# Macaron transformer layer with dilated and sparse attention over 256 tokens

A Trainium2 kernel in raw Bass, and a series of changes to it. Each change is traced through the code, then its result is given.

The kernel runs a half-weighted feed-forward network, an attention block with 6 dilated and 10 sparse heads, and a second half-weighted network, each followed by a normalization of `resid`. Weights stream through a four-slot `stage`; the scalar engine rounds each block into `w_hi`, the vector engine stores the remainder in `w_lo`, and the tensor engine sums three products per pair into bank pairs A and B. The gate sums, the `compress` products and some transposes share `bank[7]`. Every engine is its own program, ordered only by counting semaphores such as `lo_ready`, `block_used`, `c_used` and `hid_copied`. Five of these counters receive one increment at the start, so a wait can name "one more than the work done so far".

## The inputs

The reference program's inputs, by name, type and shape:

~~~text
x: float32 [1, 256, 2048]
positions: int32 [1, 256]
ln1_g: float32 [1, 2048]
ln1_b: float32 [1, 2048]
ffn1_w1: float32 [1, 2048, 5632]
ffn1_w3: float32 [1, 2048, 5632]
ffn1_w2: float32 [1, 5632, 2048]
w_in: float32 [1, 2048, 5150]
gate_b: float32 [1, 30]
cmp_pe: float32 [1, 2, 32, 128]
cmp_w1: float32 [1, 2, 4096, 256]
cmp_b1: float32 [1, 2, 256]
cmp_w2: float32 [1, 2, 256, 128]
cmp_b2: float32 [1, 2, 128]
w_out: float32 [1, 2048, 2048]
ln2_g: float32 [1, 2048]
ln2_b: float32 [1, 2048]
ffn2_w1: float32 [1, 2048, 5632]
ffn2_w3: float32 [1, 2048, 5632]
ffn2_w2: float32 [1, 5632, 2048]
ln3_g: float32 [1, 2048]
ln3_b: float32 [1, 2048]
~~~

## The kernel

This version passes the check below. Parts that the changes do not touch are left out, as marked.

~~~python
from contextlib import ExitStack
import concourse.bass as bass
from concourse import mybir
F32 = mybir.dt.float32
F32R = mybir.dt.float32r
I32 = mybir.dt.int32
ALU = mybir.AluOpType
ACT = mybir.ActivationFunctionType
AX = mybir.AxisListType
P = 128
SEQ = 256
NT = SEQ // P
DM = 2048
KT = DM // P
DFF = 5632
FT = DFF // P
HD = 128
N_DIL = 6
N_NSA = 10
KV_GROUPS = 2
NSA_GROUP = N_NSA // KV_GROUPS
N_BRANCH = 3
N_GATE = N_NSA * N_BRANCH
CMP_BLOCK = 32
CMP_STRIDE = 16
CMP_HIDDEN = 256
N_CMP = (SEQ - CMP_BLOCK) // CMP_STRIDE + 1
ROWS_CMP = KV_GROUPS * N_CMP
IN_COLS = 5150
GATE_COL = IN_COLS - N_GATE
SCALE = float(HD) ** -0.5
ALPHA = 2.0 ** 0.25
EPS = 1e-5
BK = 4
BN = 512
STAGES = 4
SPLITS = 2
UP_COLS = BN // 2
UP_CHUNKS = DFF // UP_COLS
UP_F = UP_COLS // P
DOWN_CHUNKS = DM // BN
PROJ_CHUNKS = 10
OUT_CHUNKS = DM // BN
DOWN_K = [4] * 8 + [3] * 4
DOWN_BLOCKS = len(DOWN_K)
assert sum(DOWN_K) == FT and DOWN_BLOCKS % STAGES == 0 and KT // BK == STAGES
Q_UP1 = 0
Q_DOWN1 = Q_UP1 + UP_CHUNKS
Q_PROJ = Q_DOWN1 + DOWN_CHUNKS * DOWN_BLOCKS // STAGES
Q_OUT = Q_PROJ + PROJ_CHUNKS
Q_UP2 = Q_OUT + OUT_CHUNKS
Q_DOWN2 = Q_UP2 + UP_CHUNKS
Q_END = Q_DOWN2 + DOWN_CHUNKS * DOWN_BLOCKS // STAGES
PROJ_FROM = [3584, 4096, 4608, 2048, 2560, 3072, 0, 512, 1024, 1536]
COL_KC, COL_VC, COL_KS, COL_VS, COL_KW, COL_VW = range(0, 1536, 256)
COL_VA_TAIL, COL_QN, COL_QA, COL_KA, COL_VA = 1536, 1792, 3072, 3840, 4608
PROJ_COLS = PROJ_CHUNKS * BN
ROPE_RUNS = [(1, COL_KS, 2), (2, COL_KW, 2), (3, COL_QN, 2), (4, 2048, 4), (5, 2560, 4),
             (6, 3072, 4), (7, 3584, 4), (8, 4096, 4)]
TURNED = [COL_KS, COL_KS + HD, COL_KW, COL_KW + HD] + list(range(COL_QN, COL_VA, HD))
T_KS, T_KW, T_QN, T_QA, T_KA = 0, 2, 4, 14, 20
CMP_K = 8
CMP_BLOCKS = 2 * CMP_BLOCK // CMP_K
TWO_PI_1, TWO_PI_2 = 6.28125, 0.0019350051879882812
TWO_PI_3 = 6.283185307179586 - TWO_PI_1 - TWO_PI_2
PI = 3.1415925
MAGIC = 12582912.0
UNITS = [(h, t, "dil") for h in range(N_DIL) for t in range(NT)]
UNITS += [(N_DIL + h, t, b) for h in range(N_NSA) for t in range(NT) for b in ("slc", "win")]
NU = len(UNITS)
HEAD_LAST = {h: max(u for u in range(NU) if UNITS[u][0] == h) for h in range(N_DIL + N_NSA)}
LAG_TURN, LAG_PV = 3, 4
E_RING = 4
STEP_CMP_OUT, STEP_CMP_TURN, STEP_CMP_SCORE = 1, 5, 7
def layer(nc, x, positions, ln1_g, ln1_b, ffn1_w1, ffn1_w3, ffn1_w2, w_in, gate_b, cmp_pe, cmp_w1,
# ... lines 76 to 78 left out
    def at(name, shape, dt, offset):
        return nc.alloc_sbuf_tensor_at(name, shape, dt, offset=base + offset)
# ... lines 81 to 88 left out
    HT = o
# ... lines 90 to 99 left out
    SMALL = o
# ... lines 101 to 137 left out
    FREE = o
# ... lines 139 to 152 left out
    rt = at("rt", [P, 2, 2, 2, HD // 2], F32, o)
    hid_part = at("hid_part", [P, CMP_BLOCKS, 2, ROWS_CMP], F32, o + 2048)
    o += 4096
    assert o <= HT + 2 * FT * SEQ * 4
# ... lines 157 to 193 left out
    with ExitStack() as ctx:
        bank = [ctx.enter_context(nc.psum_tensor(f"bank{i}", [P, 512], F32)) for i in range(8)]
        def sem(name):
            return ctx.enter_context(nc.semaphore(name))
# ... lines 198 to 209 left out
        resid_step, resid_ready = sem("resid_step"), sem("resid_ready")
        silu_ready, gated_ready, hid_turned, hT_hi_ready, hT_ready = (
            sem("silu_ready"), sem("gated_ready"), sem("hid_turned"), sem("hT_hi_ready"), sem("hT_ready"))
        down_added, out_added = sem("down_added"), sem("out_added")
        proj_copied_a, proj_copied_v, wg_hi_ready, wg_ready, gate_summed, gate_biased, gates_ready = (
            sem("proj_copied_a"), sem("proj_copied_v"), sem("wg_hi_ready"), sem("wg_ready"), sem("gate_summed"), sem("gate_biased"),
            sem("gates_ready"))
        tok_turned, tok_copied, flat_step, flat_ready = (
            sem("tok_turned"), sem("tok_copied"), sem("flat_step"), sem("flat_ready"))
        c_hi_ready, c_lo_ready, c_used, hid_copied = (
            sem("c_hi_ready"), sem("c_lo_ready"), sem("c_used"), sem("hid_copied"))
        rope_step, roped = sem("rope_step"), sem("roped")
        qk_turned, qk_even, qk_odd = sem("qk_turned"), sem("qk_even"), sem("qk_odd")
# ... lines 223 to 236 left out
        def rows(w, kt, n):
            return w[kt * P:(kt + n) * P, :].rearrange("(k p) n -> p k n", p=P)
        @block.sync
        def _(sp):
            def slot_free(q, s):
                if not (isinstance(q, int) and q == 0):
                    sp.wait_ge(lo_ready, 4 * q + s - 3)
            def load_up(w1, w3, q, c):
                for s in range(STAGES):
                    slot_free(q, s)
                    for half, w in enumerate((w1, w3)):
                        sp.dma_start(stage[:, s, :, half * UP_COLS:(half + 1) * UP_COLS],
                                     rows(w, s * BK, BK)[:, :, bass.ds(c * UP_COLS, UP_COLS)]
                                     ).then_inc(stage_full[s], 16)
            def load_block(w, q, s, kt, n, col):
                slot_free(q, s)
                for a, b in ((0, 2), (2, n)):
                    sp.dma_start(stage[:, s, a:b, :], rows(w, kt + a, b - a)[:, :, bass.ds(col, BN)]
                                 ).then_inc(stage_full[s], 16)
            def load_down(w2, q0):
                with sp.Fori(0, DOWN_CHUNKS) as n:
                    for b, k in enumerate(DOWN_K):
                        load_block(w2, q0 + n * (DOWN_BLOCKS // STAGES) + b // STAGES, b % STAGES,
                                   sum(DOWN_K[:b]), k, n * BN)
# ... lines 261 to 264 left out
            load_up(ffn1_w1[0], ffn1_w3[0], 0, 0)
            with sp.Fori(1, UP_CHUNKS) as c:
                load_up(ffn1_w1[0], ffn1_w3[0], Q_UP1 + c, c)
            load_down(ffn1_w2[0], Q_DOWN1)
            for p in range(PROJ_CHUNKS):
                for s in range(STAGES):
                    load_block(w_in[0], Q_PROJ + p, s, s * BK, BK, PROJ_FROM[p])
                    if s == 1 and p >= 2:
                        cb = p - 2
                        if cb == 0:
                            sp.wait_ge(flat_ready, 2)
                        else:
                            sp.wait_ge(c_lo_ready, cb)
                        sp.dma_start(cstage[:, :, :],
                                     cmp_w1[0, cb // 4][(cb % 4) * CMP_K * P:(cb % 4 + 1) * CMP_K * P, :]
                                     .rearrange("(k p) n -> p k n", p=P)).then_inc(cstage_full, 16)
            with sp.Fori(0, OUT_CHUNKS) as n:
                for s in range(STAGES):
                    load_block(w_out[0], Q_OUT + n, s, s * BK, BK, n * BN)
            with sp.Fori(0, UP_CHUNKS) as c:
                load_up(ffn2_w1[0], ffn2_w3[0], Q_UP2 + c, c)
            load_down(ffn2_w2[0], Q_DOWN2)
# ... lines 287 to 293 left out
        def _(pe):
            def product(acc, a, b, start, stop):
                pe.matmul(acc, a[0], b[0], start=start, stop=False)
                pe.matmul(acc, a[0], b[1], start=False, stop=False)
                return pe.matmul(acc, a[1], b[0], start=False, stop=stop)
            def split_block(accs, src, q, s, kt, n, first, last):
                pe.wait_ge(lo_ready, 4 * q + s + 1)
                for k in range(n):
                    for t in range(NT):
                        col = slice(t * P, (t + 1) * P)
                        mm = product(accs[t][:, :], (src[0][:, kt + k, col], src[1][:, kt + k, col]),
                                     (w_hi[:, s % 2, k, :], w_lo[:, s % 2, k, :]),
                                     first and k == 0, last and k == n - 1)
                mm.then_inc(block_used, 1)
            xT, hT = (xT_hi, xT_lo), (hT_hi, hT_lo)
            A, B = bank[0:2], bank[2:4]
            T = bank[4]
            def turn_input(n0, src_ready):
                for j in range(KT // 2):
                    n = n0 + j
                    if j % 2 == 0:
                        src_ready(j // 2)
                    if n >= 2:
                        pe.wait_ge(in_full, n - 1)
                    for k in range(2):
                        for t in range(NT):
                            mm = pe.transpose(bank[5 + n % 2][:, k * SEQ + t * P:k * SEQ + (t + 1) * P],
                                              resid[:, t, (2 * j + k) * P:(2 * j + k + 1) * P], ident[:, :])
                    mm.then_inc(in_turned, 1)
            def turn_hidden(m):
                pe.wait_ge(gated_ready, m + 1)
                pe.wait_ge(hT_ready, m + 1)
                for f in range(UP_F):
                    for t in range(NT):
                        mm = pe.transpose(T[:, f * SEQ + t * P:f * SEQ + (t + 1) * P],
                                          gated[:, t, f * P:(f + 1) * P], ident[:, :])
                mm.then_inc(hid_turned, 1)
            def up_chunk(q, accs, m, n0=None):
                for s in range(STAGES):
                    if n0 is not None:
                        pe.wait_ge(in_ready, n0 + 2 * (s + 1))
                    split_block(accs, xT, q, s, s * BK, BK, s == 0, s == STAGES - 1)
                    if s == 0 and n0 is None:
                        turn_hidden(m - 1)
            def up(q0, m0, n0):
                up_chunk(q0, A, m0, n0)
                with pe.Fori(0, (UP_CHUNKS - 2) // 2) as i:
                    up_chunk(q0 + 1 + 2 * i, B, m0 + 1 + 2 * i)
                    up_chunk(q0 + 2 + 2 * i, A, m0 + 2 + 2 * i)
                up_chunk(q0 + UP_CHUNKS - 1, B, m0 + UP_CHUNKS - 1)
                turn_hidden(m0 + UP_CHUNKS - 1)
            def down(q0, m0, d0):
                with pe.Fori(0, DOWN_CHUNKS // 2) as i:
                    for j, accs in enumerate((A, B)):
                        if j == 1:
                            pe.wait_ge(down_added, d0 + 2 * i + 1)
                        for b, k in enumerate(DOWN_K):
                            if j == 0 and b == DOWN_BLOCKS - 1:
                                pe.wait_ge(hT_ready, m0 + UP_CHUNKS + 1)
                            split_block(accs, hT, q0 + (2 * i + j) * (DOWN_BLOCKS // STAGES) + b // STAGES,
                                        b % STAGES, sum(DOWN_K[:b]), k, b == 0, b == DOWN_BLOCKS - 1)
                    pe.wait_ge(down_added, d0 + 2 * i + 2)
            pe.sem_inc(c_used, 1)
            pe.wait_ge(ident_ready, 2)
            pe.wait_ge(vecs_loaded, 16 * 6)
            pe.transpose(bank[7][:, 0:P], vecs[:, :], ident[:, :])
            pe.transpose(bank[7][:, P:P + 4], b1rows[:, :], ident[0:4, 0:4]).then_inc(vecs_turned, 1)
            turn_input(0, lambda q: pe.wait_ge(x_loaded[q], 16))
            up(Q_UP1, 0, 0)
            down(Q_DOWN1, 0, 0)
            turn_input(8, lambda q: pe.wait_ge(z_ready, q + 1))
            def proj_chunk(p, accs, n0=None):
                for s in range(STAGES):
                    if n0 is not None:
                        pe.wait_ge(in_ready, n0 + 2 * (s + 1))
                    split_block(accs, xT, Q_PROJ + p, s, s * BK, BK, s == 0, s == STAGES - 1)
            def compress(cb):
                pe.wait_ge(c_lo_ready, cb + 1)
                pe.wait_ge(hid_copied, cb + 1)
                for half in range(2):
                    hcol = slice(half * P, (half + 1) * P)
                    acc = bank[7][:, half * 32:half * 32 + ROWS_CMP]
                    for k in range(CMP_K):
                        f = (slice(None), bass.ds(cb * CMP_K + k, 1), slice(None))
                        mm = product(acc, (c_hi[:, k, hcol], c_lo[:, k, hcol]),
                                     (flat_hi[f].rearrange("p a n -> p (a n)"),
                                      flat_lo[f].rearrange("p a n -> p (a n)")), k == 0, k == CMP_K - 1)
                mm.then_inc(c_used, 1)
            proj_chunk(0, A, 8)
            split_block(B, xT, Q_PROJ + 1, 0, 0, BK, True, False)
            pe.wait_ge(proj_copied_a, 1)
            pe.wait_ge(proj_copied_v, 1)
            for a in range(4):
# ... lines 387 to 395 left out
                    mm = product(bank[7][:, t * 32:t * 32 + N_GATE], (xT_hi[:, k, col], xT_lo[:, k, col]),
                                 (wg_hi[:, k, :], wg_lo[:, k, :]), k == 0, k == KT - 1)
            mm.then_inc(gate_summed, 1)
            split_block(B, xT, Q_PROJ + 1, 2, 2 * BK, BK, False, False)
            split_block(B, xT, Q_PROJ + 1, 3, 3 * BK, BK, False, True)
            pe.wait_ge(gate_biased, 1)
            pe.wait_ge(flat_ready, 2)
            with pe.Fori(0, (PROJ_CHUNKS - 2) // 2) as i:
                for j, accs in enumerate((A, B)):
                    pe.wait_ge(proj_copied_a, 2 * i + j + 1)
                    pe.wait_ge(proj_copied_v, 2 * i + j + 1)
                    proj_chunk(2 * i + j + 2, accs)
                    compress(2 * i + j)
            pe.wait_ge(roped, len(ROPE_RUNS))
            pe.wait_ge(hid_copied, CMP_BLOCKS + 1)
            for n in range(len(TURNED) // 2):
                if n >= 2:
                    pe.wait_ge(qk_odd if n % 2 else qk_even, n // 2)
                for a in range(2):
                    for t in range(NT):
                        col = TURNED[2 * n + a]
                        mm = pe.transpose(bank[6 + n % 2][:, a * SEQ + t * P:a * SEQ + (t + 1) * P],
                                          proj[:, t, col:col + HD], ident[:, :])
                mm.then_inc(qk_turned, 1)
            pe.wait_ge(qk_even, 7)
            pe.wait_ge(qk_odd, 6)
            pe.wait_ge(proj_copied_a, PROJ_CHUNKS)
            pe.wait_ge(proj_copied_v, PROJ_CHUNKS)
            def q_slot(h):
                return T_QA + h if h < N_DIL else T_QN + h - N_DIL
            def scores(u):
                h, t, br = UNITS[u]
                k = {"dil": T_KA + h, "slc": T_KS + (h - N_DIL) // NSA_GROUP,
                     "win": T_KW + (h - N_DIL) // NSA_GROUP}[br]
                if u >= 2:
                    pe.wait_ge(masked_ready, u - 1)
                n = (t + 1) * P
                pe.matmul(bank[u % 2][:, 0:n], qkT[:, q_slot(h), t * P:(t + 1) * P], qkT[:, k, 0:n],
                          start=True, stop=True).then_inc(scored, 1)
# ... lines 435 to 447 left out
            def values(u):
                h, t, br = UNITS[u]
                if t == 0 and br != "win" and h >= 2:
                    pe.wait_ge(mix_ready, h - 1)
                pe.wait_ge(probsT_ready, u + 1)
# ... lines 453 to 459 left out
                for k in range(t + 1):
                    mm = pe.matmul(o, proj[:, k, col:col + HD], probsT[:, u % 2, k, :],
                                   start=(br == "dil" and k == 0), stop=(br != "slc" and k == t))
                mm.then_inc(valued, 1)
            for step in range(NU + LAG_PV):
# ... lines 465 to 482 left out
                if step == STEP_CMP_SCORE:
                    pe.wait_ge(kcT_ready, 1)
                    for t in range(NT):
                        for h in range(N_NSA):
                            c = (t * N_NSA + h) * N_CMP
                            mm = pe.matmul(bank[6][:, c:c + N_CMP], qkT[:, T_QN + h, t * P:(t + 1) * P],
                                           kcT[:, h // NSA_GROUP, :], start=True, stop=True)
                    mm.then_inc(cmp_scored, 1)
                if step >= LAG_TURN and step - LAG_TURN < NU:
                    turn_probs(step - LAG_TURN)
                if step >= LAG_PV:
                    values(step - LAG_PV)
            pe.wait_ge(mix_ready, N_DIL + N_NSA)
            with pe.Fori(0, OUT_CHUNKS // 2) as i:
                for j, accs in enumerate((A, B)):
                    if j == 1:
                        pe.wait_ge(out_added, 2 * i + 1)
                    for s in range(STAGES):
                        split_block(accs, xT, Q_OUT + 2 * i + j, s, s * BK, BK, s == 0, s == STAGES - 1)
                pe.wait_ge(out_added, 2 * i + 2)
            turn_input(16, lambda q: pe.wait_ge(z_ready, 4 + q + 1))
            up(Q_UP2, UP_CHUNKS, 16)
            down(Q_DOWN2, UP_CHUNKS, DOWN_CHUNKS)
        @block.scalar
        def _(act):
            def hi(q, s):
                act.wait_ge(stage_full[s], 32 * q + 32)
                if not (isinstance(q, int) and 4 * q + s < SPLITS):
                    act.wait_ge(block_used, 4 * q + s + 1 - SPLITS)
                act.activation(w_hi[:, s % SPLITS, :, :], stage[:, s, :, :], ACT.Copy).then_inc(hi_ready, 1)
            def full_input(n0, vec):
                for j in range(KT // 2):
                    n = n0 + j
                    act.wait_ge(in_turned, n + 1)
                    if n >= 2:
                        act.wait_ge(in_ready, n - 1)
                    if vec is None:
                        act.activation(turned_f32[:, n % 2, :], bank[5 + n % 2][:, :], ACT.Copy
                                       ).then_inc(in_full, 1)
                        continue
                    for k in range(2):
                        kt = 2 * j + k
                        a = act.activation(turned_f32[:, n % 2, k * SEQ:(k + 1) * SEQ],
                                           bank[5 + n % 2][:, k * SEQ:(k + 1) * SEQ], ACT.Identity,
                                           scale=vecsT[:, vec + kt:vec + kt + 1],
                                           bias=vecsT[:, vec + KT + kt:vec + KT + kt + 1])
                    a.then_inc(in_full, 1)
            def up_step(q, accs, m, m0, turn):
                hi(q, 1)
                hi(q, 2)
                if turn:
                    act.wait_ge(hid_turned, m)
                    act.activation(hT_hi[:, bass.ds(UP_F * (m - 1 - m0), UP_F), :],
                                   bank[4][:, :].rearrange("p (f n) -> p f n", f=UP_F), ACT.Copy
                                   ).then_inc(hT_hi_ready, 1)
# ... lines 538 to 542 left out
            A, B = bank[0:2], bank[2:4]
            def up(q0, m0):
                up_step(q0, A, m0, m0, False)
                with act.Fori(0, (UP_CHUNKS - 2) // 2) as i:
                    up_step(q0 + 1 + 2 * i, B, m0 + 1 + 2 * i, m0, True)
                    up_step(q0 + 2 + 2 * i, A, m0 + 2 + 2 * i, m0, True)
                m = m0 + UP_CHUNKS - 1
                up_step(q0 + UP_CHUNKS - 1, B, m, m0, True)
                act.wait_ge(hid_turned, m + 1)
                act.activation(hT_hi[:, FT - UP_F:FT, :], bank[4][:, :].rearrange("p (f n) -> p f n", f=UP_F),
                               ACT.Copy).then_inc(hT_hi_ready, 1)
            def std_of(l):
                act.wait_ge(aggr_ready, l + 1)
                act.activation(std[:, :], mv[:, :, 1], ACT.Sqrt, bias=eps_t[:, :]).then_inc(std_ready, 1)
# ... lines 557 to 571 left out
            act.activation(sin_t[:, :, :], red[:, 0, 0:NT, :], ACT.Sin)
            act.activation(cos_t[:, :, :], red[:, 1, 0:NT, :], ACT.Sin)
            act.activation(cos_c[:, 1, :], red[:, 0, NT, :], ACT.Sin)
            act.activation(cos_c[:, 0, :], red[:, 1, NT, :], ACT.Sin).then_inc(trig_ready, 1)
            full_input(0, None)
            hi(0, 0)
            up(Q_UP1, 0)
            with act.Fori(0, DOWN_CHUNKS) as n:
                for b in range(1, DOWN_BLOCKS + 1):
                    hi(Q_DOWN1 + (DOWN_BLOCKS // STAGES) * n + b // STAGES, b % STAGES)
            std_of(0)
            full_input(8, 0)
            def compress_hi(cb):
                act.wait_ge(cstage_full, 16 * cb + 16)
                act.wait_ge(c_used, cb + 1)
                act.activation(c_hi[:, :, :], cstage[:, :, :], ACT.Copy).then_inc(c_hi_ready, 1)
            def proj_step(p, accs, cb=None):
                hi(Q_PROJ + p, 1)
                hi(Q_PROJ + p, 2)
                if cb is not None:
                    compress_hi(cb)
                hi(Q_PROJ + p, 3)
                hi(Q_PROJ + p + 1, 0)
                act.wait_ge(block_used, 4 * (Q_PROJ + p) + 4)
                act.activation(proj[:, 0, bass.ds(p * BN, BN)], accs[0][:, :], ACT.Copy
                               ).then_inc(proj_copied_a, 1)
            proj_step(0, A)
            proj_step(1, B)
            act.wait_ge(gate_biased, 1)
# ... lines 601 to 613 left out
            def exps(u):
                h, t, br = UNITS[u]
                n = (t + 1) * P
                act.wait_ge(negmax_ready, u + 1)
                if u >= E_RING:
                    act.wait_ge(probs_turned, u - E_RING + 1)
                act.activation(probs[:, u % E_RING, 0:n], masked[:, u % 2, 0:n], ACT.Exp,
                               bias=negmax[:, u:u + 1], scale=SCALE, accum_out=rowsum[:, u:u + 1]
                               ).then_inc(exp_ready, 1)
            def take_turned(u):
                h, t, br = UNITS[u]
                act.wait_ge(probs_turned, u + 1)
                if u >= 2:
                    act.wait_ge(valued, u - 1)
                if br == "slc":
                    act.activation(cprT[:, t, :], bank[2 + u % 2][0:N_CMP, 2 * P:3 * P], ACT.Copy
                                   ).then_inc(cmpT_ready, 1)
                act.activation(probsT[:, u % 2, 0:t + 1, :],
                               bank[2 + u % 2][:, 0:(t + 1) * P].rearrange("p (k n) -> p k n", n=P), ACT.Copy
                               ).then_inc(probsT_ready, 1)
            def mix_hi(h):
                act.wait_ge(valued, HEAD_LAST[h] + 1)
                act.activation(xT_hi[:, h, :], bank[4 + h % 2][:, 0:SEQ], ACT.Copy).then_inc(mix_hi_ready, 1)
            for step in range(NU + LAG_PV):
                if step < NU:
                    exps(step)
                if step == STEP_CMP_SCORE + 2:
                    act.wait_ge(cmp_shifted, 1)
                    act.activation(cex[:, :, :, :], csc[:, :, :, :], ACT.Exp, scale=SCALE).then_inc(cmp_exp, 1)
                if step >= LAG_TURN and step - LAG_TURN < NU:
                    take_turned(step - LAG_TURN)
                for h in HEAD_LAST:
# ... lines 646 to 653 left out
            full_input(16, 2 * KT)
            up(Q_UP2, UP_CHUNKS)
            for b in range(1, DOWN_CHUNKS * DOWN_BLOCKS):
                hi(Q_DOWN2 + b // STAGES, b % STAGES)
# ... lines 658 to 665 left out
        def _(dve):
            A, B = bank[0:2], bank[2:4]
            def lo(q, s):
                dve.wait_ge(hi_ready, 4 * q + s + 1)
                dve.tensor_tensor(w_lo[:, s % SPLITS, :, :], stage[:, s, :, :], w_hi[:, s % SPLITS, :, :],
                                  ALU.subtract).then_inc(lo_ready, 1)
            def split_input(n0):
                for j in range(KT // 2):
                    n = n0 + j
                    src = turned_f32[:, n % 2, :].rearrange("p (k n) -> p k n", k=2)
                    dve.wait_ge(in_full, n + 1)
                    dve.tensor_copy(xT_hi[:, 2 * j:2 * j + 2, :], src).then_inc(in_hi, 1)
                    dve.wait_ge(in_hi, n + 1)
                    dve.tensor_tensor(xT_lo[:, 2 * j:2 * j + 2, :], src, xT_hi[:, 2 * j:2 * j + 2, :],
                                      ALU.subtract).then_inc(in_ready, 1)
            def hidden_lo(m, f):
                dve.wait_ge(hT_hi_ready, m + 1)
                part = (slice(None), bass.ds(f, UP_F), slice(None))
                dve.tensor_tensor(hT_lo[part], bank[4][:, :].rearrange("p (f n) -> p f n", f=UP_F),
                                  hT_hi[part], ALU.subtract).then_inc(hT_ready, 1)
            def up_step(q, accs, m, m0, turn):
                lo(q, 1)
                lo(q, 2)
                if turn:
                    hidden_lo(m - 1, UP_F * (m - 1 - m0))
                lo(q, 3)
                lo(q + 1, 0)
                for t in range(NT):
                    dve.wait_ge(silu_ready, 2 * m + t + 1)
                    g = dve.tensor_tensor(gated[:, t, :], silu[:, t, :], accs[t][:, UP_COLS:BN], ALU.mult)
                g.then_inc(gated_ready, 1)
            def up(q0, m0, r):
                up_step(q0, A, m0, m0, False)
                with dve.Fori(0, (UP_CHUNKS - 2) // 2) as i:
                    up_step(q0 + 1 + 2 * i, B, m0 + 1 + 2 * i, m0, True)
                    up_step(q0 + 2 + 2 * i, A, m0 + 2 + 2 * i, m0, True)
                dve.wait_ge(resid_ready, r)
                m = m0 + UP_CHUNKS - 1
                up_step(q0 + UP_CHUNKS - 1, B, m, m0, True)
                hidden_lo(m, FT - UP_F)
            def add(accs, q_end, n, factor, added, a0, s0):
                dve.wait_ge(block_used, 4 * q_end)
                cols = bass.ds(n * BN, BN)
                for t in range(NT):
                    a = dve.scalar_tensor_tensor(out=resid[:, t, cols], in0=accs[t][:, :], scalar=factor,
                                                 in1=resid[:, t, cols], op0=ALU.mult, op1=ALU.add)
                a.then_inc(added, 1)
                dve.wait_ge(added, a0 + n + 2)
                for t in range(NT):
                    a = dve.bn_stats(bn[:, t, bass.ds(n, 1), :].rearrange("p a s -> p (a s)"), resid[:, t, cols])
                a.then_inc(stat_step, 1)
            def down_step(q0, n, accs, last=False):
                per = DOWN_BLOCKS // STAGES
                for b in range(1, DOWN_BLOCKS + (not last)):
                    lo(q0 + per * n + b // STAGES, b % STAGES)
            def norm(l, s_end):
                dve.wait_ge(stat_step, s_end)
                for t in range(NT):
                    a = dve.bn_aggr(mv[:, t, :], bn[:, t, :, :].rearrange("p c s -> p (c s)"))
                a.then_inc(aggr_ready, 1)
                dve.wait_ge(std_ready, l + 1)
                if l < 2:
                    dve.reciprocal(rstd[:, :], std[:, :]).then_inc(rstd_ready, 1)
                    dve.wait_ge(rstd_ready, l + 1)
                    for q in range(4):
                        for t in range(NT):
                            piece = resid[:, t, q * BN:(q + 1) * BN]
                            a = dve.tensor_scalar(piece, piece, mv[:, t, 0:1], rstd[:, t:t + 1],
                                                  ALU.subtract, ALU.mult)
                        a.then_inc(z_ready, 1)
            steps = [0]
            def step(ins):
                ins.then_inc(pos_step, 1)
                steps[0] += 1
                dve.wait_ge(pos_step, steps[0])
            for counter in (hT_ready, down_added, out_added, hid_copied):
                dve.sem_inc(counter, 1)
            dve.memset(ang[:, :, :], 0.0)
            dve.wait_ge(pos_loaded, 16 * 5)
            dve.tensor_copy(pos_f[:, 0:NT], pos_i[:, 0:NT])
            step(dve.tensor_tensor(pos_f[0:N_CMP, NT:NT + 1], pos_i[0:N_CMP, NT:NT + 1],
                                   pos_i[0:N_CMP, NT + 1:NT + 2], ALU.add))
            for t in range(NT):
                dve.tensor_scalar(ang[:, t, :], invf_bc[:, :], pos_f[:, t:t + 1], None, ALU.mult)
            step(dve.tensor_scalar(ang[0:N_CMP, NT, :], invf_bc[0:N_CMP, :], pos_f[0:N_CMP, NT:NT + 1], 0.5,
                                   ALU.mult, ALU.mult))
            step(dve.tensor_scalar(turns[:, :, :], ang[:, :, :], 0.15915494309189535, MAGIC, ALU.mult, ALU.add))
            step(dve.tensor_scalar(turns[:, :, :], turns[:, :, :], MAGIC, None, ALU.subtract))
            for part in (TWO_PI_1, TWO_PI_2, TWO_PI_3):
                step(dve.scalar_tensor_tensor(out=ang[:, :, :], in0=turns[:, :, :], scalar=-part, in1=ang[:, :, :],
                                              op0=ALU.mult, op1=ALU.add))
# ... lines 757 to 767 left out
            with dve.Fori(0, DOWN_CHUNKS // 2) as i:
                for j, accs in enumerate((A, B)):
                    down_step(Q_DOWN1, 2 * i + j, accs)
                    add(accs, Q_DOWN1 + (DOWN_BLOCKS // STAGES) * (2 * i + j + 1), 2 * i + j, 0.5, down_added, 0, 0)
            norm(0, 4)
            split_input(8)
            def proj_step(p, accs, between=None, cb=None):
                lo(Q_PROJ + p, 1)
                if between:
                    between()
                lo(Q_PROJ + p, 2)
                if cb is not None:
                    dve.wait_ge(c_hi_ready, cb + 1)
                    dve.tensor_tensor(c_lo[:, :, :], cstage[:, :, :], c_hi[:, :, :], ALU.subtract
                                      ).then_inc(c_lo_ready, 1)
                lo(Q_PROJ + p, 3)
                lo(Q_PROJ + p + 1, 0)
                dve.wait_ge(block_used, 4 * (Q_PROJ + p) + 4)
                dve.tensor_copy(proj[:, 1, bass.ds(p * BN, BN)], accs[1][:, :]).then_inc(proj_copied_v, 1)
                if cb is not None:
                    dve.wait_ge(c_used, cb + 2)
                    dve.tensor_copy(hid_part[:, bass.ds(cb, 1), :, :].rearrange("p a h r -> p (a h) r"),
                                    bank[7][:, 0:64].rearrange("p (h r) -> p h r", r=32)[:, :, 0:ROWS_CMP]
                                    ).then_inc(hid_copied, 1)
            def take_tokens():
                dve.wait_ge(tok_turned, 1)
                for a in range(2):
                    c = dve.tensor_copy(tokT[:, 2 * a:2 * a + 2, :],
                                        bank[5 + a][:, :].rearrange("p (a n) -> p a n", a=2))
                c.then_inc(tok_copied, 1)
            proj_step(0, A)
            proj_step(1, B, take_tokens)
            dve.wait_ge(gate_summed, 1)
            dve.wait_ge(attn_loaded, 16 * 4)
            for t in range(NT):
                a = dve.tensor_tensor(gates[:, t, :], bank[7][:, t * 32:t * 32 + N_GATE], gate_b_bc[:, :], ALU.add)
            a.then_inc(gate_biased, 1)
            dve.wait_ge(resid_ready, 2)
            with dve.Fori(0, (PROJ_CHUNKS - 2) // 2) as i:
                proj_step(2 * i + 2, A, None, 2 * i)
                proj_step(2 * i + 3, B, None, 2 * i + 1)
            parts = hid_part[:, :, :, :].rearrange("p (j c) h r -> p c j (h r)", c=CMP_BLOCKS // 2)
            total = hid_sum[:, :, :, :].rearrange("p j h r -> p j (h r)")
            dve.wait_ge(hid_copied, CMP_BLOCKS + 1)
            dve.tensor_tensor(total, parts[:, 0], parts[:, 1], ALU.add).then_inc(hid_step, 1)
            for c in (2, 3):
                dve.wait_ge(hid_step, c - 1)
                a = dve.tensor_tensor(total, total, parts[:, c], ALU.add)
                a.then_inc(hid_step if c == 2 else hid_sum_ready, 1)
            for n in range(0, len(TURNED) // 2, 2):
                dve.wait_ge(qk_turned, n + 1)
                dve.tensor_copy(qkT[:, 2 * n:2 * n + 2, :], bank[6][:, :].rearrange("p (a n) -> p a n", a=2)
                                ).then_inc(qk_even, 1)
            def mask_scores(u):
                h, t, br = UNITS[u]
                n = (t + 1) * P
                m = dmask if br == "dil" else cmask
                dve.wait_ge(scored, u + 1)
                if u >= 2:
                    dve.wait_ge(exp_ready, u - 1)
                dve.tensor_tensor_reduce(masked[:, u % 2, 0:n], bank[u % 2][:, 0:n], m[:, SEQ - n:SEQ], 1.0, -3e38,
                                         ALU.add, ALU.max, rowmax[:, u:u + 1]).then_inc(masked_ready, 1)
                dve.wait_ge(masked_ready, u + 1)
                dve.tensor_scalar(negmax[:, u:u + 1], rowmax[:, u:u + 1], -SCALE, None, ALU.mult
                                  ).then_inc(negmax_ready, 1)
# ... lines 833 to 844 left out
            def mix_lo(h):
                dve.wait_ge(mix_hi_ready, h + 1)
                dve.tensor_tensor(xT_lo[:, h, :], bank[4 + h % 2][:, 0:SEQ], xT_hi[:, h, :], ALU.subtract
                                  ).then_inc(mix_ready, 1)
            def chain(sem_, count):
                def go(ins):
                    ins.then_inc(sem_, 1)
                    count[0] += 1
                    dve.wait_ge(sem_, count[0])
                return go
# ... lines 855 to 916 left out
            with dve.Fori(0, OUT_CHUNKS // 2) as i:
                for j, accs in enumerate((A, B)):
# ... lines 919 to 922 left out
                    lo(q + 1, 0)
                    add(accs, q + 1, 2 * i + j, 1.0, out_added, 0, 4)
            norm(1, 8)
            split_input(16)
            up(Q_UP2, UP_CHUNKS, 3)
            for n in range(DOWN_CHUNKS):
                accs = (A, B)[n % 2]
                down_step(Q_DOWN2, n, accs, n == DOWN_CHUNKS - 1)
                add(accs, Q_DOWN2 + (DOWN_BLOCKS // STAGES) * (n + 1), n, 0.5, down_added, DOWN_CHUNKS, 8)
            norm(2, 12)
            dve.reciprocal(rstd[:, :], std[:, :]).then_inc(inv_ready, 1)
# ... lines 934 to 944 left out
        def _(pool):
# ... lines 946 to 954 left out
            def scale_resid(g, b, bc, turned, n_before):
                pool.wait_ge(in_turned, turned)
                for q in range(4):
                    n = 3 * (n_before + q)
                    if q:
                        pool.wait_ge(resid_step, n)
                    cols = slice(q * BN, (q + 1) * BN)
                    for a, v in enumerate((g, b)):
                        pool.dma_start(bc[:, a, :], v[0:1, cols].broadcast_to([P, BN])).then_inc(bc_loaded, 16)
                    pool.wait_ge(bc_loaded, 32 * (n_before + q + 1))
                    pool.tensor_scalar(bc[:, :, :], bc[:, :, :], ALPHA, None, ALU.mult).then_inc(resid_step, 1)
                    for i, op in enumerate((ALU.mult, ALU.add)):
                        pool.wait_ge(resid_step, n + i + 1)
                        for t in range(NT):
                            r = pool.tensor_tensor(resid[:, t, cols], resid[:, t, cols], bc[:, i, :], op)
                        r.then_inc(resid_step, 1)
                pool.wait_ge(resid_step, 3 * (n_before + 4))
                pool.sem_inc(resid_ready, 1)
            pool.wait_ge(block_used, 4 * Q_PROJ)
            pool.dma_start(wg[:, :, :], w_in[0][:, GATE_COL:IN_COLS].rearrange("(k p) n -> p k n", p=P)
# ... lines 975 to 1007 left out
            for p, col, heads in ROPE_RUNS:
# ... lines 1009 to 1012 left out
                    sin = sin_t[:, t, :].unsqueeze(1).unsqueeze(1).broadcast_to([P, 2, 2, HD // 2])
                    for h in range(0, heads, 2):
                        v = proj[:, t, col + h * HD:col + (h + 2) * HD].rearrange("p (h x d) -> p h x d", h=2, x=2)
                        if n:
                            pool.wait_ge(rope_step, 2 * n)
                        pool.tensor_tensor(rt[:, 0], v, cos, ALU.mult)
                        pool.tensor_tensor(rt[:, 1], v, sin, ALU.mult).then_inc(rope_step, 1)
                        pool.wait_ge(rope_step, 2 * n + 1)
                        pool.tensor_tensor(v[:, :, 0, :], rt[:, 0, :, 0, :], rt[:, 1, :, 1, :], ALU.subtract)
                        pool.tensor_tensor(v[:, :, 1, :], rt[:, 0, :, 1, :], rt[:, 1, :, 0, :], ALU.add
                                           ).then_inc(rope_step, 1)
                        n += 1
                pool.wait_ge(rope_step, 2 * n)
                pool.sem_inc(roped, 1)
            pool.wait_ge(c_used, CMP_BLOCKS + 1)
            pool.dma_start(cw2[:, :, :], cmp_w2[0].rearrange("j (h p) d -> p (j h) d", p=P)).then_inc(cw2_loaded, 16)
            pool.dma_start(b2_bc[:, :, :], cmp_b2[0:1].broadcast_to([N_CMP, 2, HD])).then_inc(cw2_loaded, 16)
            scale_resid(ln2_g, ln2_b, bc2, 3 * KT // 2, 4)
            pool.wait_ge(block_used, 4 * Q_DOWN2)
            pool.dma_start(ln3_g_bc[:, :], ln3_g[0:1, :].broadcast_to([P, DM])).then_inc(ln3_loaded, 16)
            pool.dma_start(ln3_b_bc[:, :], ln3_b[0:1, :].broadcast_to([P, DM])).then_inc(ln3_loaded, 16)
            pool.wait_ge(ln3_loaded, 32)
            for q in range(4):
                for t in range(NT):
                    piece = resid[:, t, q * BN:(q + 1) * BN]
                    pool.wait_ge(final_g, q * NT + t + 1)
                    pool.tensor_tensor(piece, piece, ln3_b_bc[:, q * BN:(q + 1) * BN], ALU.add
                                       ).then_inc(final_b, 1)
_INS = ["x", "positions", "ln1_g", "ln1_b", "ffn1_w1", "ffn1_w3", "ffn1_w2", "w_in", "gate_b", "cmp_pe", "cmp_w1",
        "cmp_b1", "cmp_w2", "cmp_b2", "w_out", "ln2_g", "ln2_b", "ffn2_w1", "ffn2_w3", "ffn2_w2", "ln3_g", "ln3_b"]
def _constants():
    import numpy as np
    f = np.float32
    inv_freq = (f(10000.0) ** (-np.arange(0, HD, 2, dtype=f) / f(HD))).astype(f)[None, :]
    d = (P + np.arange(P)[:, None]) - np.arange(SEQ)[None, :]
    causal = np.where(d >= 0, 0.0, -1e30).astype(f)
    count = (d <= 128) * 1 + (d % 4 == 0) * 1 + (d % 16 == 0) * 1
    dil = np.where((d >= 0) & (count > 0), np.log(np.maximum(count, 1)) / SCALE, -1e30).astype(f)
    token = np.arange(SEQ).reshape(NT, P).T[:, :, None]
    seen = np.arange(N_CMP) * CMP_STRIDE + CMP_BLOCK - 1 <= token
    cmp = np.stack([np.where(seen, 0.0, -1e30), seen * 1.0], axis=1).astype(f)
    return {"inv_freq": inv_freq, "dil_mask": dil, "causal_mask": causal, "cmp_mask": cmp}
def kernel(**inputs):
# ... lines 1056 to 1062 left out
    for name, a in {**given, **_constants()}.items():
        arrays[f"in_{name}"] = a
        args.append(nc.dram_tensor(f"in_{name}", a.shape, _mybir.dt.from_np(a.dtype), kind="ExternalInput").ap())
    args.append(nc.dram_tensor("out_0", (1, SEQ, DM), F32, kind="ExternalOutput").ap())
# ... lines 1067 to 1070 left out
~~~

## The check

Each version is built for the chip and then run in the instruction-level simulator with its race detector on. The run must end, and the outputs must be finite and agree with the reference within bounds. A version can fail by a data race (a PSUM bank conflict among them), a semaphore race, a deadlock, NaN or inf, wrong values, a read of memory that it has not written, or a refusal by the build. The simulator fills memory that was never written with NaN and refuses most reads of bytes that still belong to an earlier tile.

## Change 1, to the kernel above

~~~diff
--- before.py
+++ after.py
@@ -322,7 +322,8 @@
                     mm.then_inc(in_turned, 1)
             def turn_hidden(m):
                 pe.wait_ge(gated_ready, m + 1)
-                pe.wait_ge(hT_ready, m + 1)
+                if not (isinstance(m, int) and m == 0):
+                    pe.wait_ge(hT_ready, m)
                 for f in range(UP_F):
                     for t in range(NT):
                         mm = pe.transpose(T[:, f * SEQ + t * P:f * SEQ + (t + 1) * P],
@@ -346,14 +347,13 @@
                 with pe.Fori(0, DOWN_CHUNKS // 2) as i:
                     for j, accs in enumerate((A, B)):
                         if j == 1:
-                            pe.wait_ge(down_added, d0 + 2 * i + 1)
+                            pe.wait_ge(down_added, d0 + 2 * i)
                         for b, k in enumerate(DOWN_K):
                             if j == 0 and b == DOWN_BLOCKS - 1:
-                                pe.wait_ge(hT_ready, m0 + UP_CHUNKS + 1)
+                                pe.wait_ge(hT_ready, m0 + UP_CHUNKS)
                             split_block(accs, hT, q0 + (2 * i + j) * (DOWN_BLOCKS // STAGES) + b // STAGES,
                                         b % STAGES, sum(DOWN_K[:b]), k, b == 0, b == DOWN_BLOCKS - 1)
-                    pe.wait_ge(down_added, d0 + 2 * i + 2)
-            pe.sem_inc(c_used, 1)
+                    pe.wait_ge(down_added, d0 + 2 * i + 1)
             pe.wait_ge(ident_ready, 2)
             pe.wait_ge(vecs_loaded, 16 * 6)
             pe.transpose(bank[7][:, 0:P], vecs[:, :], ident[:, :])
@@ -369,7 +369,8 @@
                     split_block(accs, xT, Q_PROJ + p, s, s * BK, BK, s == 0, s == STAGES - 1)
             def compress(cb):
                 pe.wait_ge(c_lo_ready, cb + 1)
-                pe.wait_ge(hid_copied, cb + 1)
+                if not (isinstance(cb, int) and cb == 0):
+                    pe.wait_ge(hid_copied, cb)
                 for half in range(2):
                     hcol = slice(half * P, (half + 1) * P)
                     acc = bank[7][:, half * 32:half * 32 + ROWS_CMP]
@@ -407,7 +408,7 @@
                     proj_chunk(2 * i + j + 2, accs)
                     compress(2 * i + j)
             pe.wait_ge(roped, len(ROPE_RUNS))
-            pe.wait_ge(hid_copied, CMP_BLOCKS + 1)
+            pe.wait_ge(hid_copied, CMP_BLOCKS)
             for n in range(len(TURNED) // 2):
                 if n >= 2:
                     pe.wait_ge(qk_odd if n % 2 else qk_even, n // 2)
@@ -496,10 +497,10 @@
             with pe.Fori(0, OUT_CHUNKS // 2) as i:
                 for j, accs in enumerate((A, B)):
                     if j == 1:
-                        pe.wait_ge(out_added, 2 * i + 1)
+                        pe.wait_ge(out_added, 2 * i)
                     for s in range(STAGES):
                         split_block(accs, xT, Q_OUT + 2 * i + j, s, s * BK, BK, s == 0, s == STAGES - 1)
-                pe.wait_ge(out_added, 2 * i + 2)
+                pe.wait_ge(out_added, 2 * i + 1)
             turn_input(16, lambda q: pe.wait_ge(z_ready, 4 + q + 1))
             up(Q_UP2, UP_CHUNKS, 16)
             down(Q_DOWN2, UP_CHUNKS, DOWN_CHUNKS)
@@ -583,7 +584,8 @@
             full_input(8, 0)
             def compress_hi(cb):
                 act.wait_ge(cstage_full, 16 * cb + 16)
-                act.wait_ge(c_used, cb + 1)
+                if not (isinstance(cb, int) and cb == 0):
+                    act.wait_ge(c_used, cb)
                 act.activation(c_hi[:, :, :], cstage[:, :, :], ACT.Copy).then_inc(c_hi_ready, 1)
             def proj_step(p, accs, cb=None):
                 hi(Q_PROJ + p, 1)
@@ -710,7 +712,7 @@
                     a = dve.scalar_tensor_tensor(out=resid[:, t, cols], in0=accs[t][:, :], scalar=factor,
                                                  in1=resid[:, t, cols], op0=ALU.mult, op1=ALU.add)
                 a.then_inc(added, 1)
-                dve.wait_ge(added, a0 + n + 2)
+                dve.wait_ge(added, a0 + n + 1)
                 for t in range(NT):
                     a = dve.bn_stats(bn[:, t, bass.ds(n, 1), :].rearrange("p a s -> p (a s)"), resid[:, t, cols])
                 a.then_inc(stat_step, 1)
@@ -738,8 +740,6 @@
                 ins.then_inc(pos_step, 1)
                 steps[0] += 1
                 dve.wait_ge(pos_step, steps[0])
-            for counter in (hT_ready, down_added, out_added, hid_copied):
-                dve.sem_inc(counter, 1)
             dve.memset(ang[:, :, :], 0.0)
             dve.wait_ge(pos_loaded, 16 * 5)
             dve.tensor_copy(pos_f[:, 0:NT], pos_i[:, 0:NT])
@@ -785,7 +785,7 @@
                 dve.wait_ge(block_used, 4 * (Q_PROJ + p) + 4)
                 dve.tensor_copy(proj[:, 1, bass.ds(p * BN, BN)], accs[1][:, :]).then_inc(proj_copied_v, 1)
                 if cb is not None:
-                    dve.wait_ge(c_used, cb + 2)
+                    dve.wait_ge(c_used, cb + 1)
                     dve.tensor_copy(hid_part[:, bass.ds(cb, 1), :, :].rearrange("p a h r -> p (a h) r"),
                                     bank[7][:, 0:64].rearrange("p (h r) -> p h r", r=32)[:, :, 0:ROWS_CMP]
                                     ).then_inc(hid_copied, 1)
@@ -808,7 +808,7 @@
                 proj_step(2 * i + 3, B, None, 2 * i + 1)
             parts = hid_part[:, :, :, :].rearrange("p (j c) h r -> p c j (h r)", c=CMP_BLOCKS // 2)
             total = hid_sum[:, :, :, :].rearrange("p j h r -> p j (h r)")
-            dve.wait_ge(hid_copied, CMP_BLOCKS + 1)
+            dve.wait_ge(hid_copied, CMP_BLOCKS)
             dve.tensor_tensor(total, parts[:, 0], parts[:, 1], ALU.add).then_inc(hid_step, 1)
             for c in (2, 3):
                 dve.wait_ge(hid_step, c - 1)
@@ -1024,7 +1024,7 @@
                         n += 1
                 pool.wait_ge(rope_step, 2 * n)
                 pool.sem_inc(roped, 1)
-            pool.wait_ge(c_used, CMP_BLOCKS + 1)
+            pool.wait_ge(c_used, CMP_BLOCKS)
             pool.dma_start(cw2[:, :, :], cmp_w2[0].rearrange("j (h p) d -> p (j h) d", p=P)).then_inc(cw2_loaded, 16)
             pool.dma_start(b2_bc[:, :, :], cmp_b2[0:1].broadcast_to([N_CMP, 2, HD])).then_inc(cw2_loaded, 16)
             scale_resid(ln2_g, ln2_b, bc2, 3 * KT // 2, 4)
~~~

The starting increments of c_used, hT_ready, down_added, out_added and hid_copied are removed, and the printed waits on them are lowered by one or, for a literal first index, skipped. Two things are to be checked: whether each wait on the five counters still stands for the same completed instruction, and whether the loop waits in compress, compress_hi and down are right when their threshold is zero.

The removed increments stood at the head of their programs: `pe.sem_inc(c_used, 1)` before `pe.wait_ge(ident_ready, 2)`, the other four before `dve.memset(ang[:, :, :], 0.0)`. An old threshold k therefore asked for k - 1 working increments. `compress` and its copy run 8 times, so waits at `CMP_BLOCKS` still ask for all 8. `hT_ready` at `m0 + UP_CHUNKS` asks for 22 `hidden_lo` results, then 44. In `add`, only chunk n's own increment reaches `a0 + n + 1`. Each wait keeps its instruction.

At cb = 0 and at i = 0 with `d0` 0, the old threshold was 1, met by an increment that followed no work; 0 or a skipped wait orders exactly as much. `compress(0)` writes `bank[7]` behind `pe.wait_ge(gate_biased, 1)`, the read of the gate sums. Before `compress_hi(0)` no `compress` has used `c_hi`. In `down`, the first product into B follows `turn_hidden(m0 + UP_CHUNKS - 1)`, whose `gated_ready` wait at 22 covers the last gating read of B. Zero is right in all three.

Verdict: it passes the check.

Result: the version passed the check.

## Change 2, on top of change 1

This one passes the check and is taken as given; a later change starts from it.

~~~diff
--- before.py
+++ after.py
@@ -347,13 +347,14 @@
                 with pe.Fori(0, DOWN_CHUNKS // 2) as i:
                     for j, accs in enumerate((A, B)):
                         if j == 1:
-                            pe.wait_ge(down_added, d0 + 2 * i)
+                            pe.wait_ge(down_added, d0 + 2 * i + 1)
                         for b, k in enumerate(DOWN_K):
                             if j == 0 and b == DOWN_BLOCKS - 1:
-                                pe.wait_ge(hT_ready, m0 + UP_CHUNKS)
+                                pe.wait_ge(hT_ready, m0 + UP_CHUNKS + 1)
                             split_block(accs, hT, q0 + (2 * i + j) * (DOWN_BLOCKS // STAGES) + b // STAGES,
                                         b % STAGES, sum(DOWN_K[:b]), k, b == 0, b == DOWN_BLOCKS - 1)
-                    pe.wait_ge(down_added, d0 + 2 * i + 1)
+                    pe.wait_ge(down_added, d0 + 2 * i + 2)
+            pe.sem_inc(c_used, 1)
             pe.wait_ge(ident_ready, 2)
             pe.wait_ge(vecs_loaded, 16 * 6)
             pe.transpose(bank[7][:, 0:P], vecs[:, :], ident[:, :])
@@ -408,7 +409,7 @@
                     proj_chunk(2 * i + j + 2, accs)
                     compress(2 * i + j)
             pe.wait_ge(roped, len(ROPE_RUNS))
-            pe.wait_ge(hid_copied, CMP_BLOCKS)
+            pe.wait_ge(hid_copied, CMP_BLOCKS + 1)
             for n in range(len(TURNED) // 2):
                 if n >= 2:
                     pe.wait_ge(qk_odd if n % 2 else qk_even, n // 2)
@@ -712,7 +713,7 @@
                     a = dve.scalar_tensor_tensor(out=resid[:, t, cols], in0=accs[t][:, :], scalar=factor,
                                                  in1=resid[:, t, cols], op0=ALU.mult, op1=ALU.add)
                 a.then_inc(added, 1)
-                dve.wait_ge(added, a0 + n + 1)
+                dve.wait_ge(added, a0 + n + 2)
                 for t in range(NT):
                     a = dve.bn_stats(bn[:, t, bass.ds(n, 1), :].rearrange("p a s -> p (a s)"), resid[:, t, cols])
                 a.then_inc(stat_step, 1)
@@ -740,6 +741,8 @@
                 ins.then_inc(pos_step, 1)
                 steps[0] += 1
                 dve.wait_ge(pos_step, steps[0])
+            for counter in (hT_ready, down_added, out_added, hid_copied):
+                dve.sem_inc(counter, 1)
             dve.memset(ang[:, :, :], 0.0)
             dve.wait_ge(pos_loaded, 16 * 5)
             dve.tensor_copy(pos_f[:, 0:NT], pos_i[:, 0:NT])
@@ -785,7 +788,7 @@
                 dve.wait_ge(block_used, 4 * (Q_PROJ + p) + 4)
                 dve.tensor_copy(proj[:, 1, bass.ds(p * BN, BN)], accs[1][:, :]).then_inc(proj_copied_v, 1)
                 if cb is not None:
-                    dve.wait_ge(c_used, cb + 1)
+                    dve.wait_ge(c_used, cb + 2)
                     dve.tensor_copy(hid_part[:, bass.ds(cb, 1), :, :].rearrange("p a h r -> p (a h) r"),
                                     bank[7][:, 0:64].rearrange("p (h r) -> p h r", r=32)[:, :, 0:ROWS_CMP]
                                     ).then_inc(hid_copied, 1)
~~~

## Change 3, on top of change 2

~~~diff
--- before.py
+++ after.py
@@ -322,8 +322,7 @@
                     mm.then_inc(in_turned, 1)
             def turn_hidden(m):
                 pe.wait_ge(gated_ready, m + 1)
-                if not (isinstance(m, int) and m == 0):
-                    pe.wait_ge(hT_ready, m)
+                pe.wait_ge(hT_ready, m + 1)
                 for f in range(UP_F):
                     for t in range(NT):
                         mm = pe.transpose(T[:, f * SEQ + t * P:f * SEQ + (t + 1) * P],
@@ -811,7 +810,7 @@
                 proj_step(2 * i + 3, B, None, 2 * i + 1)
             parts = hid_part[:, :, :, :].rearrange("p (j c) h r -> p c j (h r)", c=CMP_BLOCKS // 2)
             total = hid_sum[:, :, :, :].rearrange("p j h r -> p j (h r)")
-            dve.wait_ge(hid_copied, CMP_BLOCKS)
+            dve.wait_ge(hid_copied, CMP_BLOCKS + 1)
             dve.tensor_tensor(total, parts[:, 0], parts[:, 1], ALU.add).then_inc(hid_step, 1)
             for c in (2, 3):
                 dve.wait_ge(hid_step, c - 1)
@@ -1027,7 +1026,7 @@
                         n += 1
                 pool.wait_ge(rope_step, 2 * n)
                 pool.sem_inc(roped, 1)
-            pool.wait_ge(c_used, CMP_BLOCKS)
+            pool.wait_ge(c_used, CMP_BLOCKS + 1)
             pool.dma_start(cw2[:, :, :], cmp_w2[0].rearrange("j (h p) d -> p (j h) d", p=P)).then_inc(cw2_loaded, 16)
             pool.dma_start(b2_bc[:, :, :], cmp_b2[0:1].broadcast_to([N_CMP, 2, HD])).then_inc(cw2_loaded, 16)
             scale_resid(ln2_g, ln2_b, bc2, 3 * KT // 2, 4)
~~~

The waits on hT_ready in turn_hidden, on hid_copied before the hid_sum additions and on c_used before the cw2 load each rise by one. Two things are to be checked: whether the output loop, with its out_added waits at 2 * i and 2 * i + 1, rewrites A and B only after add has read them, and whether compress_hi rewrites c_hi only after the previous compress has finished.

`out_added` starts at 1, so the end wait at i = 0 asks for no `add`, and the wait for B at i = 1 asks only for chunk 0's. But chunk n's first product waits in `split_block` for `lo_ready` at `4 * q + s + 1`. That increment is `lo(q + 1, 0)` of the vector engine's trip n - 1, behind trip n - 2's `add`, which holds its queue until `out_added` counts the start and every chunk up to its own. So chunk 2 rewrites A after chunk 0's `add`, and chunk 3 rewrites B after chunk 1's.

`c_used` at `cb` counts the start and cb - 1 compresses. Ahead of `compress_hi(cb)`, in chunk p = cb + 2, `hi(Q_PROJ + p, 2)` waits for `block_used` at `4 * (Q_PROJ + p) + 1`: chunk p's first block, issued after `compress(cb - 1)`. The Trainium skill's TensorE page says matmuls complete in program order, so `c_hi` is free.

`compress(cb)` is kept off `bank[7]` by `c_lo_ready` at `cb + 1`, which the strict FIFO vector queue raises behind copy cb - 1. The three raised waits count the start plus all the work they name.

Verdict: it passes the check.

Result: the version passed the check.

## Change 4, to the kernel above

~~~diff
--- before.py
+++ after.py
@@ -710,7 +710,7 @@
                     a = dve.scalar_tensor_tensor(out=resid[:, t, cols], in0=accs[t][:, :], scalar=factor,
                                                  in1=resid[:, t, cols], op0=ALU.mult, op1=ALU.add)
                 a.then_inc(added, 1)
-                dve.wait_ge(added, a0 + n + 2)
+                dve.wait_ge(added, a0 + n + 1)
                 for t in range(NT):
                     a = dve.bn_stats(bn[:, t, bass.ds(n, 1), :].rearrange("p a s -> p (a s)"), resid[:, t, cols])
                 a.then_inc(stat_step, 1)
~~~

In add, the wait between the resid update and bn_stats goes from a0 + n + 2 to a0 + n + 1, with the starting increments of down_added and out_added kept. Two things are to be checked: whether bn_stats reads resid only after both scalar_tensor_tensor writes of chunk n are complete, and whether added can reach a0 + n + 1 only through chunk n's own increment.

`add` writes `resid[:, t, cols]` for t = 0 and t = 1, and only the second `scalar_tensor_tensor` carries `a.then_inc(added, 1)`. The two `bn_stats` calls read the same columns on the same engine. Between the writes and these reads stands one wait, `dve.wait_ge(added, a0 + n + 1)`. The Trainium skill's VectorE page states that the drain does not make such a read after write safe, so this place depends on what that count proves.

`down_added` and `out_added` each begin at 1. In the first network `a0` is 0: at chunk 0 the counter is 1 and the threshold is 1. At chunk n it holds 1 + n before the chunk's own increment, again equal to the threshold. In the second network `a0` is 4, and 1 + 4 + n equals 4 + n + 1. The start increment stands in for chunk n's own.

The wait is met before chunk n's writes complete, so `bn_stats` reads `resid` unordered, first at chunk 0 with the sum from `bank[0]`. The same page's trials lost the stale value with one Vector operation between, as here; the check's detector still requires the semaphore.

Verdict: it fails with a data race.

Result: the version failed with a data race.

~~~text
RaceCondition: Single-core race (core 0)
READ(resid_49) without proper synchronization with prior op WRITE(resid_49) which is DVE instruction #202, but this READ is only synchronized with DVE instructions through #200.
Prior Instruction I-6266 : DVE TensorScalarPtr out=[dt.float32@resid_49_set:R[DVE_tmp_6264][[4096, 128], [1, 512]]] in=[dt.float32@bank0_set:[[512, 128], [1, 512]], 0.5, dt.float32@resid_49_set:R[DVE_tmp_6264][[4096, 128], [1, 512]]] op0=AluOpType.mult reverse0=False op1=AluOpType.add reverse1=False apply_transpose=False is_tensor_scalar_addr=False is_scalar_tensor_tensor=True is_tensor_tensor_scan=False negate_second_output=False 
Current Instruction I-6275 : DVE BNStats out=[dt.float32@bn_78_set:R[DVE_tmp_6280][[48, 128], [1, 6]]] in=[dt.float32@resid_49_set:R[DVE_tmp_6264][[4096, 128], [1, 512]]] 
~~~
